# Two-layer adaptive-norm block: bidirectional gated linear attention, Fourier mixing, MLPs

A Trainium2 kernel in Tile, and a series of changes to it. Each change is traced through the code, then its result is given.

The kernel runs 256 tokens of width 2048 through two layers: gated linear attention with a spatial gating branch, then Fourier mixing, each followed by an MLP. Most weights stream in by `nc.sync` DMAs through `load_w`, which splits each into a float32r high part and a low remainder, so that a product with token activations is three TensorE matmuls accumulated in one of eight PSUM banks under tag `ps`. Activations live in 38 `slab` slots, and pools such as `startp`, `gla`, `sgp` and `four` are opened and closed around the phases that use them. The `Ada` object spreads the modulation products over the other work: each `step` adds one weight tile into the single `acc` slot, and `pump` spends a credit on each step. Order comes from the tracked dependencies between tiles and from slot release, which waits for every accessor of the old tile.

## The inputs

The reference program's inputs, by name, type and shape:

~~~text
x: float32 [1, 256, 2048]
c: float32 [1, 2048]
ctx: float32 [1, 256, 2048]
c_ctx: float32 [2048]
w_ada: float32 [2, 2048, 12288]
b_ada: float32 [2, 12288]
norm_gain: float32 [2, 4, 2048]
w_in: float32 [1, 2048, 7168]
w_out: float32 [1, 2048, 2048]
lb_raw: float32 [2, 3, 1024]
hg_norm_gain: float32 [1, 1024]
sg_w: float32 [1, 8, 128, 128]
sg_b: float32 [1, 8, 128]
sg_ln_gain: float32 [1, 1024]
sg_ln_bias: float32 [1, 1024]
w_fourier: float32 [1, 2048, 2048]
w_mlp_in: float32 [2, 2048, 8192]
w_mlp_out: float32 [2, 8192, 2048]
~~~

## The kernel

This version passes the check below.

~~~python
from contextlib import ExitStack
import concourse.bass as bass
import concourse.tile as tile
from concourse import bass_utils, mybir
from concourse.masks import make_identity
from concourse._compat import with_exitstack
F32 = mybir.dt.float32
F32R = mybir.dt.float32r
U8 = mybir.dt.uint8
AF = mybir.ActivationFunctionType
ALU = mybir.AluOpType
AX = mybir.AxisListType
P = 128
D = 2048
KT = 16
T = 256
EPS = 1e-6
NPAIR = 4
QSCALE = 128.0 ** -0.5
FFG = 8
@with_exitstack
def block_kernel(ctx: ExitStack, tc: tile.TileContext, a: dict, out: bass.AP, taps=None):
    nc = tc.nc
    PSUM = bass.MemoryType.PSUM
    cp = ctx.enter_context(tc.tile_pool(name="cp", bufs=1))
    sm = ctx.enter_context(tc.tile_pool(name="sm", bufs=4))
    wp = ctx.enter_context(tc.tile_pool(name="wp", bufs=2))
    ap_ = ctx.enter_context(tc.tile_pool(name="adap", bufs=2))
    sl = ctx.enter_context(tc.tile_pool(name="slab", bufs=38))
    pp = ctx.enter_context(tc.tile_pool(name="psum", bufs=8, space=PSUM))
    def ps():
        t = pp.tile([P, 512], F32, name="ps", tag="ps")
        return t
    def slab(dt=F32):
        t = sl.tile([P, 512], dt, name="slab", tag="slab")
        return t
    def mm(o, l, r, start, stop):
        nc.tensor.matmul(o, l, r, start=start, stop=stop, skip_group_check=True)
    def split(hi, lo, src):
        nc.scalar.copy(hi, src)
        nc.vector.tensor_sub(lo, src, hi.bitcast(F32))
    def load_w(src):
        n = src.shape[1]
        raw = wp.tile([P, D], F32, name="wr", tag="wr", bufs=2)
        nc.sync.dma_start(raw[:, :n], src)
        hi = wp.tile([P, D], F32R, name="wh", tag="wh")
        lo = wp.tile([P, D], F32R, name="wl", tag="wl")
        split(hi[:, :n], lo[:, :n], raw[:, :n])
        return hi, lo
    ident = cp.tile([P, P], F32, name="ident")
    make_identity(nc, ident)
    ones = cp.tile([P, P], F32, name="ones")
    nc.vector.memset(ones, 1.0)
    epsb = cp.tile([P, 1], F32, name="epsb")
    nc.vector.memset(epsb, EPS)
    masks = cp.tile([P, 8, P], U8, name="masks")
    vecT = cp.tile([P, 120], F32, name="vecT")
    gainT = cp.tile([P, 2, 4, KT], F32, name="gainT")
    vraw = sm.tile([P, P], F32, name="vraw", bufs=1)
    nc.sync.dma_start(vraw[:120], a["vecs"])
    graw = sm.tile([P, P], F32, name="graw", bufs=1)
    nc.sync.dma_start(graw, a["gains"])
    mraw = wp.tile([P, D], F32, name="wr", tag="wr", bufs=2)
    nc.sync.dma_start(mraw[:, :1024], a["masks"])
    nc.vector.tensor_copy(masks.rearrange("p a b -> p (a b)"), mraw[:, :1024])
    t0 = ps()
    nc.tensor.transpose(t0[:, :120], vraw[:120], ident[:120, :120])
    nc.scalar.copy(vecT, t0[:, :120])
    t1 = ps()
    nc.tensor.transpose(t1[:, :P], graw, ident)
    nc.scalar.copy(gainT.rearrange("p a b c -> p (a b c)"), t1[:, :P])
    sc = cp.tile([P, 2, KT], F32, name="sc")
    nc.scalar.activation(sc.rearrange("p a b -> p (a b)"), vecT[:, 0:32], AF.Silu)
    cs = cp.tile([P, KT, 4], F32R, name="cs")
    for s in range(2):
        nc.scalar.copy(cs[:, :, 2 * s], sc[:, s])
        nc.vector.tensor_sub(cs[:, :, 2 * s + 1], sc[:, s], cs[:, :, 2 * s].bitcast(F32))
    lbr = vecT[:, 32:80].rearrange("p (d l h) -> p d l h", d=2, l=3)
    lb = cp.tile([P, 2, 8], F32, name="lb")
    oml = cp.tile([P, 2, 8], F32, name="oml")
    lmx = sm.tile([P, 2, 8], F32, name="lmx", bufs=1)
    lex = sm.tile([P, 2, 3, 8], F32, name="lex", bufs=1)
    nc.vector.tensor_tensor(lmx, lbr[:, :, 0], lbr[:, :, 1], ALU.max)
    nc.vector.tensor_tensor(lmx, lmx, lbr[:, :, 2], ALU.max)
    for l in range(3):
        nc.vector.tensor_sub(lex[:, :, l], lbr[:, :, l], lmx)
    nc.scalar.activation(lex, lex, AF.Exp)
    nc.vector.tensor_add(lmx, lex[:, :, 0], lex[:, :, 1])
    nc.vector.tensor_add(lmx, lmx, lex[:, :, 2])
    nc.vector.reciprocal(lmx, lmx)
    nc.vector.tensor_mul(lb, lex[:, :, 0], lmx)
    nc.vector.tensor_scalar(oml, lb, -1.0, 1.0, ALU.mult, ALU.add)
    hgT = vecT[:, 80:88]
    b0T = vecT[:, 88:120]
    def rstd_of(ss, n):
        v = sm.tile([P, 1], F32, name="rv")
        nc.vector.tensor_scalar(v, ss, 1.0 / n, EPS, ALU.mult, ALU.add)
        s = sm.tile([P, 1], F32, name="rs")
        nc.scalar.activation(s, v, AF.Sqrt)
        r = sm.tile([P, 1], F32, name="rr")
        nc.vector.reciprocal(r, s)
        e = sm.tile([P, 1], F32, name="re")
        nc.vector.scalar_tensor_tensor(e, r, r, v, ALU.mult, ALU.mult)
        nc.vector.tensor_scalar(e, e, -0.5, 1.5, ALU.mult, ALU.add)
        r2 = sm.tile([P, 1], F32, name="rr2")
        nc.vector.tensor_mul(r2, r, e)
        return r2
    class Ada:
        order = [(0, 3), (0, 4), (0, 2), (1, 0), (1, 1), (1, 3), (1, 4), (0, 5), (1, 2), (1, 5)]
        def __init__(self):
            self.pos = 0
            self.kt = 0
            self.acc = None
            self.done = {}
            self.credit = 0.0
        def step(self):
            if self.pos >= len(self.order):
                return
            l, c = self.order[self.pos]
            if self.kt == 0:
                self.acc = ap_.tile([P, D], F32, name="acc", tag="acc", bufs=1)
                nc.gpsimd.memset(self.acc, 0.0)
                nc.sync.dma_start(self.acc[0:1, :], a["b_ada"][l:l + 1, c * D:(c + 1) * D])
            k = self.kt
            raw = ap_.tile([P, D], F32, name="ar", tag="ar")
            nc.sync.dma_start(raw, a["w_ada"][l, k * P:(k + 1) * P, c * D:(c + 1) * D])
            nc.vector.scalar_tensor_tensor(self.acc, raw, sc[:, 0, k:k + 1], self.acc, ALU.mult, ALU.add)
            self.kt += 1
            if self.kt == KT:
                self.kt = 0
                self.pos += 1
                if c in (2, 5):
                    self.done[(l, c)] = self.acc
                else:
                    self.finish_cols(l, c)
        def finish_cols(self, l, c):
            r = cp.tile([P, KT], F32, name=f"mod_{l}_{c}")
            for b in range(4):
                t = ps()
                for i in range(4):
                    j = 4 * b + i
                    nc.tensor.transpose(t[:, i * P:(i + 1) * P], self.acc[:, j * P:(j + 1) * P], ident)
                nc.vector.reduce_sum(r[:, 4 * b:4 * b + 4], t.rearrange("p (i q) -> p i q", i=4), axis=AX.X)
            if c in (1, 4):
                g = gainT[:, l, 0 if c == 1 else 2]
                nc.vector.scalar_tensor_tensor(r, r, 1.0, g, ALU.add, ALU.mult)
            self.done[(l, c)] = r
        def gate(self, l, c, dst):
            acc = self.done[(l, c)]
            gb = ap_.tile([P, D], F32, name="ar", tag="ar")
            row = l * 4 + (1 if c == 2 else 3)
            nc.sync.dma_start(gb, a["gain_rows"][row:row + 1, :].broadcast_to([P, D]))
            for b in range(4):
                t = ps()
                s = slice(b * 512, (b + 1) * 512)
                mm(t, ones, acc[:, s], True, True)
                nc.vector.tensor_mul(dst[:, s], gb[:, s], t)
        def pump(self, rate, upto):
            self.credit += rate
            while self.credit >= 1.0:
                self.credit -= 1.0
                if self.pos < upto:
                    self.step()
        def drain(self, upto):
            while self.pos < upto:
                self.step()
    ada = Ada()
    sp = tc.tile_pool(name="startp", bufs=KT)
    st_pool = sp.__enter__()
    yT = [st_pool.tile([P, 2, T], F32, name="yT", tag="yT") for _ in range(KT)]
    def prep(src, which, tok):
        raw = ap_.tile([P, D], F32, name="ar", tag="ar")
        nc.sync.dma_start(raw, src[tok * P:(tok + 1) * P, :])
        junk = ap_.tile([P, D], F32, name="acc", tag="acc", bufs=1)
        ss = sm.tile([P, 1], F32, name="ss")
        nc.scalar.activation(junk, raw, AF.Square, accum_out=ss)
        r = rstd_of(ss, D)
        nc.vector.tensor_scalar_mul(raw, raw, r)
        for b in range(4):
            t = ps()
            for i in range(4):
                j = 4 * b + i
                nc.tensor.transpose(t[:, i * P:(i + 1) * P], raw[:, j * P:(j + 1) * P], ident)
            for i in range(4):
                nc.any.tensor_copy(yT[4 * b + i][:, which, tok * P:(tok + 1) * P], t[:, i * P:(i + 1) * P])
    hL = []
    hC = []
    pair0 = [None] * 6
    def stage(j):
        rows = ps()
        for kq in range(4):
            hi, lo = load_w(a["ada_s"][j, kq])
            for k in range(4):
                kt = 4 * kq + k
                for wi, w in enumerate((hi, lo)):
                    mm(rows[0:4, :], cs[:, kt], w[:, k * 512:(k + 1) * 512],
                       kt == 0 and wi == 0, kt == KT - 1 and wi == 1)
        rsb = sm.tile([4, 512], F32, name="rsb", bufs=2)
        nc.scalar.copy(rsb, rows[0:4, :])
        tp = ps()
        for i in range(4):
            nc.tensor.transpose(tp[:, 4 * i:4 * i + 4], rsb[:, i * P:(i + 1) * P], ident[0:4, 0:4])
        cols = sm.tile([P, 4, 2, 2], F32, name="cols", bufs=2)
        nc.scalar.copy(cols.rearrange("p a b c -> p (a b c)"), tp[:, 0:16])
        mod = sm.tile([P, 2, 2, 2], F32, name="mod", bufs=2)
        nc.vector.tensor_add(mod.rearrange("p a b c -> p (a b) c"), cols[:, :, :, 0], cols[:, :, :, 1])
        for c in range(2):
            bb = b0T[:, 16 * c + 2 * j:16 * c + 2 * j + 2]
            for s in range(2):
                nc.vector.tensor_add(mod[:, c, :, s], mod[:, c, :, s], bb)
        for s in range(2):
            nc.vector.scalar_tensor_tensor(mod[:, 1, :, s], mod[:, 1, :, s], 1.0,
                                           gainT[:, 0, 0, 2 * j:2 * j + 2], ALU.add, ALU.mult)
        for i in range(2):
            kt = 2 * j + i
            y = yT[kt]
            for s, lst in ((0, hL), (1, hC)):
                h = slab(F32R)
                hh = st_pool.tile([P, T], F32, name="hh", tag="hh", bufs=2)
                nc.scalar.activation(hh, y[:, s], AF.Identity, bias=mod[:, 0, i, s:s + 1],
                                     scale=mod[:, 1, i, s:s + 1])
                split(h[:, 0:T], h[:, T:2 * T], hh)
                lst.append(h)
        hi, lo = load_w(a["w_in0"][j])
        if j == 0:
            for b in range(6):
                pair0[b] = ps()
        for i in range(2):
            kt = 2 * j + i
            first, last = kt == 0, kt == KT - 1
            for cb in range(8):
                ws = slice(i * 1024 + cb * P, i * 1024 + (cb + 1) * P)
                if cb < 4:
                    bank = pair0[cb]
                    mm3(bank[:, 0:T], hi[:, ws], lo[:, ws], hL[kt], first, last)
                    mm3(bank[:, T:2 * T], hi[:, ws], lo[:, ws], hC[kt], False, last)
                else:
                    bank = pair0[4 + (cb - 4) // 2]
                    half = (cb - 4) % 2
                    mm3(bank[:, half * T:(half + 1) * T], hi[:, ws], lo[:, ws], hL[kt],
                        first and half == 0, last)
    def mm3(o, whi, wlo, h, start, stop):
        mm(o, whi, h[:, 0:T], start, False)
        mm(o, whi, h[:, T:2 * T], False, False)
        mm(o, wlo, h[:, 0:T], False, stop)
    for tok in range(2):
        prep(a["x"], 0, tok)
    for tok in range(2):
        prep(a["ctx"], 1, tok)
    for j in range(8):
        stage(j)
    sp.__exit__(None, None, None)
    gpool_cm = tc.tile_pool(name="gla", bufs=1)
    gp = gpool_cm.__enter__()
    def gt(tag, bufs, dt=F32, n=512):
        t = gp.tile([P, n], dt, name=tag, tag=tag, bufs=bufs)
        return t
    zc = cp.tile([P, 1], F32, name="zc")
    nc.vector.memset(zc, 0.0)
    rate1 = [0.62]
    def proj_T(src, banks, with_ctx):
        hi, lo = load_w(src)
        for kt in range(KT):
            ws = slice(kt * P, (kt + 1) * P)
            first, last = kt == 0, kt == KT - 1
            mm3(banks[0], hi[:, ws], lo[:, ws], hL[kt], first, last)
            if with_ctx:
                mm3(banks[1], hi[:, ws], lo[:, ws], hC[kt], False, last)
        ada.pump(rate1[0], 3)
    class Pair:
        pass
    def evac_f(st, bank, j, d, head):
        sg = gt("sg", 2)
        nc.scalar.activation(sg, bank, AF.Sigmoid)
        fl = st.F[d][:, j * T:(j + 1) * T]
        kl = st.K[d][:, j * T:(j + 1) * T]
        lbc, omc = lb[:, d, head:head + 1], oml[:, d, head:head + 1]
        nc.vector.tensor_scalar(fl, sg[:, 0:T], omc, lbc, ALU.mult, ALU.add)
        nc.scalar.activation(kl, fl, AF.Copy, bias=1.0, scale=-1.0)
        fc = gt("fc", 1, n=T + 1)
        if d == 0:
            nc.vector.tensor_scalar(fc[:, 0:T], sg[:, T:2 * T], omc, lbc, ALU.mult, ALU.add)
            nc.vector.memset(fc[:, T:T + 1], 1.0)
            nc.scalar.activation(sg[:, 0:T], fc[:, 0:T], AF.Copy, bias=1.0, scale=-1.0)
            nc.vector.tensor_tensor_scan(sg[:, T:2 * T][:, ::-1], fc[:, 1:T + 1][:, ::-1],
                                         zc.broadcast_to([P, T]), 1.0, ALU.mult, ALU.add)
        else:
            nc.vector.tensor_scalar(fc[:, 1:T + 1], sg[:, T:2 * T], omc, lbc, ALU.mult, ALU.add)
            nc.vector.memset(fc[:, 0:1], 1.0)
            nc.scalar.activation(sg[:, 0:T], fc[:, 1:T + 1], AF.Copy, bias=1.0, scale=-1.0)
            nc.vector.tensor_tensor_scan(sg[:, T:2 * T], fc[:, 0:T],
                                         zc.broadcast_to([P, T]), 1.0, ALU.mult, ALU.add)
        kc = gt("kc", 1, n=T)
        nc.vector.tensor_mul(kc, sg[:, 0:T], sg[:, T:2 * T])
        if j == 0:
            st.kTps[d] = ps()
        for s in range(2):
            nc.tensor.transpose(st.kTps[d][:, (2 * j + s) * P:(2 * j + s + 1) * P], kc[:, s * P:(s + 1) * P], ident)
        if j == 1:
            st.kT[d] = gt("kT", 2)
            nc.scalar.copy(st.kT[d], st.kTps[d])
    def pair_project(p):
        st = Pair()
        st.F = [gt("F", 3), gt("F", 3)]
        st.K = [gt("K", 3), gt("K", 3)]
        st.kTps = [None, None]
        st.kT = [None, None]
        st.q = gt("q", 1)
        st.g = gt("g", 1)
        for d in range(2):
            for j in range(2):
                if p == 0:
                    bank = pair0[2 * d + j]
                else:
                    bank = ps()
                    proj_T(a["w_inT"][p - 1, 2 * d + j], (bank[:, 0:T], bank[:, T:2 * T]), True)
                evac_f(st, bank, j, d, 2 * p + j)
        for which in range(2):
            if p == 0:
                bank = pair0[4 + which]
            else:
                bank = ps()
                for j in range(2):
                    hi, lo = load_w(a["w_inT"][p - 1, 4 + 2 * which + j])
                    for kt in range(KT):
                        ws = slice(kt * P, (kt + 1) * P)
                        mm3(bank[:, j * T:(j + 1) * T], hi[:, ws], lo[:, ws], hL[kt],
                            kt == 0 and j == 0, kt == KT - 1)
                    ada.pump(rate1[0], 3)
            nc.scalar.activation(st.q if which == 0 else st.g, bank, AF.Silu)
        nc.vector.tensor_scalar_mul(st.q, st.q, QSCALE)
        vb = [ps(), ps()]
        for kh in range(2):
            hi, lo = load_w(a["w_ini"][p, kh])
            for k in range(8):
                kt = 8 * kh + k
                ws = slice(k * T, (k + 1) * T)
                for s, h in ((0, hL[kt]), (1, hC[kt])):
                    for t in range(2):
                        o = vb[s][:, t * T:(t + 1) * T]
                        tk3(o, h, t, hi[:, ws], lo[:, ws], kt == 0 and t == 0, kt == KT - 1)
            ada.pump(rate1[0], 3)
        st.v = gt("v", 2)
        nc.scalar.copy(st.v, vb[0])
        vc = gt("vc", 1)
        nc.scalar.copy(vc, vb[1])
        sps = ps()
        for d in range(2):
            for j in range(2):
                for s in range(2):
                    mm(sps[:, (2 * d + j) * P:(2 * d + j + 1) * P],
                       st.kT[d][:, (2 * j + s) * P:(2 * j + s + 1) * P],
                       vc[:, s * T + j * P:s * T + (j + 1) * P], d == 0 and j == 0 and s == 0, s == 1)
        st.S = gt("S", 1)
        nc.scalar.copy(st.S, sps)
        return st
    def tk3(o, h, t, whi, wlo, start, stop):
        hh = h[:, t * P:(t + 1) * P]
        hl = h[:, T + t * P:T + (t + 1) * P]
        mm(o, hh, whi, start, False)
        mm(o, hh, wlo, False, False)
        mm(o, hl, whi, False, stop)
    mix = [None] * KT
    def gla(p, st):
        Ff, Fb = st.F
        KF, KB = st.K
        SC = gp.tile([P, 2, 2, T], F32, name="SC", tag="SC", bufs=1)
        SC4 = SC.rearrange("p h s (u t) -> p h (s u) t", u=2)
        Kt = gt("Kt", 1)
        Qt = gt("Qt", 1)
        QF = gt("QF", 1)
        nc.vector.tensor_add(Kt, KF, KB)
        nc.vector.tensor_mul(QF, st.q, Ff)
        def scores(K_, Q_):
            t = ps()
            for j in range(2):
                for s in range(2):
                    c = slice(j * T + s * P, j * T + (s + 1) * P)
                    mm(t[:, (2 * j + s) * P:(2 * j + s + 1) * P], K_[:, c], Q_[:, c], True, True)
            return t.rearrange("p (h s t) -> p h s t", h=2, s=2)
        t = scores(Kt, st.q)
        nc.scalar.copy(SC4[:, :, 0:4:3], t)
        QB = gt("QB", 1)
        nc.vector.tensor_mul(QB, st.q, Fb)
        B = 1
        lev = 0
        while B <= 64:
            def v(x):
                return x.rearrange("p (n u b) -> p n u b", u=2, b=B)
            Kt = gt("Kt", 1)
            Qt = gt("Qt", 1)
            nc.scalar.copy(v(Kt)[:, :, 0], v(KF)[:, :, 0])
            nc.scalar.copy(v(Kt)[:, :, 1], v(KB)[:, :, 1])
            nc.scalar.copy(v(Qt)[:, :, 0], v(QB)[:, :, 0])
            nc.scalar.copy(v(Qt)[:, :, 1], v(QF)[:, :, 1])
            t = scores(Kt, Qt)
            mk = masks[:, lev, None, None, :].broadcast_to([P, 2, 2, P])
            for j in range(2):
                nc.vector.copy_predicated(SC4[:, j, 0:4:3], masks[:, lev, None, :].broadcast_to([P, 2, P]), t[:, j])
            grow(v, Ff, Fb, KF, KB, QF, QB, B, True)
            B *= 2
            lev += 1
        t = ps()
        for j in range(2):
            a0 = slice(j * T, j * T + P)
            a1 = slice(j * T + P, (j + 1) * T)
            mm(t[:, (2 * j) * P:(2 * j + 1) * P], KF[:, a0], QF[:, a1], True, True)
            mm(t[:, (2 * j + 1) * P:(2 * j + 2) * P], KB[:, a1], QB[:, a0], True, True)
        nc.scalar.copy(SC4[:, :, 1:3], t.rearrange("p (h s t) -> p h s t", h=2, s=2))
        grow(lambda x: x.rearrange("p (n u b) -> p n u b", u=2, b=P), Ff, Fb, KF, KB, QF, QB, P, False)
        o = ps()
        for j in range(2):
            oj = o[:, j * T:(j + 1) * T]
            for s in range(2):
                mm(oj, st.v[:, s * T + j * P:s * T + (j + 1) * P], SC[:, j, s], j == 0 and s == 0, False)
            mm(oj, st.S[:, j * P:(j + 1) * P], QF[:, j * T:(j + 1) * T], False, False)
            mm(oj, st.S[:, (2 + j) * P:(3 + j) * P], QB[:, j * T:(j + 1) * T], False, True)
        sq = gt("ot", 1)
        nc.scalar.activation(sq, o, AF.Square)
        ss = ps()
        mm(ss, ones, sq, True, True)
        rs = gt("ot", 1)
        nc.scalar.activation(rs, ss, AF.Sqrt, bias=epsb, scale=1.0 / P)
        nc.vector.reciprocal(rs, rs)
        nc.vector.tensor_mul(rs, rs, st.g)
        for j in range(2):
            c = slice(j * T, (j + 1) * T)
            ot = gt("oo", 1, n=T)
            nc.vector.scalar_tensor_tensor(ot, o[:, c], hgT[:, 2 * p + j:2 * p + j + 1], rs[:, c], ALU.mult, ALU.mult)
            m = slab(F32R)
            split(m[:, 0:T], m[:, T:2 * T], ot)
            mix[2 * p + j] = m
    def grow(v, Ff, Fb, KF, KB, QF, QB, B, keep):
        n = 512 // (2 * B)
        f = v(Ff)
        b = v(Fb)
        def bc(x):
            return x.broadcast_to([P, n, B])
        if keep:
            nc.vector.tensor_mul(v(KF)[:, :, 0], v(KF)[:, :, 0], bc(f[:, :, 1, 0:1]))
            nc.vector.tensor_mul(v(KB)[:, :, 1], v(KB)[:, :, 1], bc(b[:, :, 0, 0:1]))
        nc.vector.tensor_mul(v(QF)[:, :, 1], v(QF)[:, :, 1], bc(f[:, :, 0, 0:1]))
        nc.vector.tensor_mul(v(QB)[:, :, 0], v(QB)[:, :, 0], bc(b[:, :, 1, 0:1]))
        if keep:
            nc.vector.tensor_mul(f[:, :, 0, 0], f[:, :, 0, 0], f[:, :, 1, 0])
            nc.vector.tensor_mul(b[:, :, 0, 0], b[:, :, 0, 0], b[:, :, 1, 0])
    for p in range(NPAIR):
        st = pair_project(p)
        gla(p, st)
    gpool_cm.__exit__(None, None, None)
    spool_cm = tc.tile_pool(name="sgp", bufs=1)
    gp = spool_cm.__enter__()
    lng = gt("lng", 2, n=1024)
    nc.sync.dma_start(lng, a["sg_ln"][0:1, :].broadcast_to([P, 1024]))
    lnb = gt("lng", 2, n=1024)
    nc.sync.dma_start(lnb, a["sg_ln"][1:2, :].broadcast_to([P, 1024]))
    swT = gt("swT", 1, n=1024)
    nc.sync.dma_start(swT, a["sg_wT"])
    sbr = gp.tile([1, 8, T], F32, name="sbr")
    for n in range(2):
        nc.sync.dma_start(sbr[:, :, n * P:(n + 1) * P], a["sg_b"])
    vt = [gt("vt", 2, n=1024) for _ in range(2)]
    for nb in range(2):
        b = [ps(), ps()]
        for kq in range(4):
            hi, lo = load_w(a["w_inv"][nb, kq])
            for k in range(4):
                kt = 4 * kq + k
                for t in range(2):
                    tk3(b[t], hL[kt], t, hi[:, k * 512:(k + 1) * 512], lo[:, k * 512:(k + 1) * 512],
                        kt == 0, kt == KT - 1)
            ada.pump(rate1[0], 3)
        for t in range(2):
            nc.scalar.activation(vt[t][:, nb * 512:(nb + 1) * 512], b[t], AF.Gelu_apprx_tanh)
    for t in range(2):
        bs = sm.tile([P, 2, 6], F32, name="bs", bufs=2)
        for nb in range(2):
            nc.vector.bn_stats(bs[:, nb], vt[t][:, nb * 512:(nb + 1) * 512])
        mv = sm.tile([P, 2], F32, name="mv", bufs=2)
        nc.vector.bn_aggr(mv, bs.rearrange("p a b -> p (a b)"))
        r = rstd_of(mv[:, 1:2], 1.0)
        nc.vector.tensor_scalar(vt[t], vt[t], mv[:, 0:1], r, ALU.subtract, ALU.mult)
        nc.vector.tensor_mul(vt[t], vt[t], lng)
        nc.vector.tensor_add(vt[t], vt[t], lnb)
    for g in range(8):
        ub = ps()
        proj_T(a["w_inu"][g], (ub[:, 0:T],), False)
        u = gt("u", 2, n=T)
        nc.scalar.activation(u, ub[:, 0:T], AF.Gelu_apprx_tanh)
        mx = ps()
        for n in range(2):
            mm(mx[:, n * P:(n + 1) * P], vt[n][:, g * P:(g + 1) * P], swT[:, g * P:(g + 1) * P], n == 0, False)
        mm(mx[:, 0:T], ones[0:1, :], sbr[:, g], False, True)
        nc.vector.tensor_mul(u, u, mx[:, 0:T])
        m = slab(F32R)
        split(m[:, 0:T], m[:, T:2 * T], u)
        mix[8 + g] = m
    spool_cm.__exit__(None, None, None)
    rp = ctx.enter_context(tc.tile_pool(name="rp", bufs=2))
    x = [[slab() for _ in range(4)] for _ in range(2)]
    y = [[None] * 4 for _ in range(2)]
    ssp = [None, None]
    def tokens_product(lhs, w, with_pump, order=None):
        for t in range(2):
            ssp[t] = sm.tile([P, 4], F32, name="ssp", bufs=4)
        for nb in range(4):
            b = [ps(), ps()]
            for kq in range(4):
                hi, lo = load_w(w[nb, kq])
                for k in range(4):
                    kt = 4 * kq + k
                    for t in range(2):
                        c = slice(k * 512, (k + 1) * 512)
                        tk3(b[t], lhs[kt], t, hi[:, c], lo[:, c], kt == 0, kt == KT - 1)
                with_pump()
            for t in range(2):
                y[t][nb] = slab()
                nc.scalar.copy(y[t][nb], b[t])
                junk = rp.tile([P, 512], F32, name="junk", tag="junk")
                nc.scalar.activation(junk, b[t], AF.Square, accum_out=ssp[t][:, nb:nb + 1])
    def post_norm(t, gate):
        s = sm.tile([P, 1], F32, name="ss")
        nc.vector.reduce_sum(s, ssp[t], axis=AX.X)
        r = rstd_of(s, D)
        sx = sm.tile([P, 4], F32, name="ssx", bufs=4)
        for nb in range(4):
            c = slice(nb * 512, (nb + 1) * 512)
            nc.vector.scalar_tensor_tensor(y[t][nb], y[t][nb], r, gate[:, c], ALU.mult, ALU.mult)
            nc.vector.tensor_add(x[t][nb], x[t][nb], y[t][nb])
            junk = rp.tile([P, 512], F32, name="junk", tag="junk")
            nc.scalar.activation(junk, x[t][nb], AF.Square, accum_out=sx[:, nb:nb + 1])
        return sx
    def pre_norm(t, sx, A, B, h):
        s = sm.tile([P, 1], F32, name="ss")
        nc.vector.reduce_sum(s, sx, axis=AX.X)
        r = rstd_of(s, D)
        for nb in range(4):
            xs = rp.tile([P, 512], F32, name="xs", tag="xs")
            nc.vector.tensor_scalar_mul(xs, x[t][nb], r)
            tp = ps()
            for i in range(4):
                nc.tensor.transpose(tp[:, i * P:(i + 1) * P], xs[:, i * P:(i + 1) * P], ident)
            hh = rp.tile([P, 512], F32, name="hh", tag="hh")
            for i in range(4):
                kt = 4 * nb + i
                c = slice(i * P, (i + 1) * P)
                nc.scalar.activation(hh[:, c], tp[:, c], AF.Identity, bias=B[:, kt:kt + 1], scale=A[:, kt:kt + 1])
            for i in range(4):
                kt = 4 * nb + i
                c = slice(i * P, (i + 1) * P)
                hi = h[kt][:, t * P:(t + 1) * P]
                nc.vector.tensor_copy(hi, hh[:, c])
                nc.vector.tensor_sub(h[kt][:, T + t * P:T + (t + 1) * P], hh[:, c], hi.bitcast(F32))
    def residual(l, c, next_mods):
        gate = rp.tile([P, D], F32, name="gate", tag="gate", bufs=1)
        ada.gate(l, c, gate)
        h = None
        if next_mods is not None:
            h = [slab(F32R) for _ in range(KT)]
        for t in range(2):
            sx = post_norm(t, gate)
            if h is not None:
                pre_norm(t, sx, ada.done[next_mods[1]], ada.done[next_mods[0]], h)
        return h
    def load_x():
        for t in range(2):
            for nb in range(4):
                nc.sync.dma_start(x[t][nb], a["x"][t * P:(t + 1) * P, nb * 512:(nb + 1) * 512])
    load_x()
    tokens_product(mix, a["w_out"], lambda: ada.pump(rate1[0], 3))
    ada.drain(3)
    h = residual(0, 2, ((0, 3), (0, 4)))
    def mlp(l, h, rate, upto):
        pool_cm = tc.tile_pool(name=f"mlp{l}", bufs=12)
        hp = pool_cm.__enter__()
        tiles = {}
        def up(f2):
            bank = ps()
            for j in range(2):
                hi, lo = load_w(a["w1"][l, 2 * f2 + j])
                for kt in range(KT):
                    ws = slice(kt * P, (kt + 1) * P)
                    mm3(bank[:, j * T:(j + 1) * T], hi[:, ws], lo[:, ws], h[kt], j == 0 and kt == 0, kt == KT - 1)
                ada.pump(rate, upto)
            r = rp.tile([P, 512], F32, name="hh", tag="hh")
            nc.scalar.activation(r, bank, AF.Relu)
            nc.scalar.activation(r, r, AF.Square)
            tl = hp.tile([P, 2, 2, T], F32R, name="h1", tag="h1", bufs=6)
            rv = r.rearrange("p (j t) -> p j t", j=2)
            nc.scalar.copy(tl[:, :, 0], rv)
            nc.vector.tensor_sub(tl[:, :, 1], rv, tl[:, :, 0].bitcast(F32))
            tiles[f2] = tl
        def down(g):
            for nb in range(4):
                b = [ps(), ps()]
                for kh in range(2):
                    hi, lo = load_w(a["w2"][l, g, nb, kh])
                    for k in range(4):
                        f = 4 * kh + k
                        tl = tiles[4 * g + f // 2][:, f % 2].rearrange("p u t -> p (u t)")
                        c = slice(k * 512, (k + 1) * 512)
                        for t in range(2):
                            tk3(b[t], tl, t, hi[:, c], lo[:, c], f == 0, f == 7)
                    ada.pump(rate, upto)
                for t in range(2):
                    if g == 0:
                        y[t][nb] = slab()
                        nc.scalar.copy(y[t][nb], b[t])
                    else:
                        nc.vector.tensor_add(y[t][nb], y[t][nb], b[t])
                    if g == 7:
                        junk = rp.tile([P, 512], F32, name="junk", tag="junk")
                        nc.scalar.activation(junk, y[t][nb], AF.Square, accum_out=ssp[t][:, nb:nb + 1])
        for t in range(2):
            ssp[t] = sm.tile([P, 4], F32, name="ssp", bufs=4)
        for f2 in range(4):
            up(f2)
        for g in range(8):
            if g < 7:
                up(4 * g + 4)
            down(g)
            if g < 7:
                for f2 in range(4 * g + 5, 4 * g + 8):
                    up(f2)
        pool_cm.__exit__(None, None, None)
    mlp(0, h, 0.64, 8)
    ada.drain(8)
    h = residual(0, 5, ((1, 0), (1, 1)))
    fpool_cm = tc.tile_pool(name="four", bufs=2)
    fp = fpool_cm.__enter__()
    dhi, dlo = load_w(a["dft512"])
    chi, clo = load_w(a["dft256"])
    fmix = [None] * KT
    U = []
    for g in range(4):
        uu = []
        for t in range(2):
            b = ps()
            for k in range(4):
                kt = 4 * g + k
                c = slice(k * 512, (k + 1) * 512)
                tk3(b, h[kt], t, dhi[:, c], dlo[:, c], k == 0, k == 3)
            ur = fp.tile([P, 640], F32, name="ur", tag="ur")
            nc.scalar.copy(ur[:, 0:512], b)
            nc.vector.tensor_copy(ur[:, 512:513], ur[:, 256:257])
            nc.vector.tensor_copy(ur[:, 513:640], ur[:, 1:128])
            nc.vector.memset(ur[:, 256:257], 0.0)
            uh = fp.tile([P, 640], F32R, name="uh", tag="uh", bufs=4)
            ul = fp.tile([P, 640], F32R, name="ul", tag="ul", bufs=4)
            split(uh, ul, ur)
            uu.append((uh, ul))
        U.append(uu)
        def second(o, col, which, start):
            for t in range(2):
                uh, ul = uu[t]
                cc = slice(col, col + P)
                wc = slice((which * 2 + t) * T, (which * 2 + t + 1) * T)
                st_ = start and t == 0
                mm(o, uh[:, cc], chi[:, wc], st_, False)
                mm(o, uh[:, cc], clo[:, wc], False, False)
                mm(o, ul[:, cc], chi[:, wc], False, t == 1)
        for m in range(2):
            b = ps()
            second(b[:, 0:T], m * P, 0, True)
            second(b[:, T:2 * T], 256 + m * P, 1, False)
            qs = rp.tile([P, 512], F32, name="hh", tag="hh")
            nc.scalar.copy(qs[:, 0:T], b[:, T:2 * T])
            yy = rp.tile([P, 512], F32, name="xs", tag="xs")
            nc.vector.tensor_sub(yy[:, 0:T], b[:, 0:T], qs[:, 0:T])
            if m == 1:
                nc.vector.tensor_add(yy[:, T:2 * T], b[:, 0:T], qs[:, 0:T])
            else:
                b2 = ps()
                second(b2[:, 0:T], 512, 0, True)
                nc.vector.tensor_add(yy[:, T:2 * T], b2[:, 0:T], qs[:, 0:T])
            for u in range(2):
                tl = slab(F32R)
                split(tl[:, 0:T], tl[:, T:2 * T], yy[:, u * T:(u + 1) * T])
                fmix[4 * g + 2 * m + u] = tl
    tokens_product(fmix, a["w_f"], lambda: ada.pump(1.0, 9))
    ada.drain(9)
    fpool_cm.__exit__(None, None, None)
    h = residual(1, 2, ((1, 3), (1, 4)))
    mlp(1, h, 0.15, 10)
    ada.drain(10)
    residual(1, 5, None)
    for t in range(2):
        for nb in range(4):
            nc.sync.dma_start(out[t * P:(t + 1) * P, nb * 512:(nb + 1) * 512], x[t][nb])
def _layout(inputs):
    import numpy as np
    g = {k: np.asarray(v) for k, v in inputs.items()}
    f = np.ascontiguousarray
    arr = {}
    arr["x"] = f(g["x"][0])
    arr["ctx"] = f(g["ctx"][0])
    arr["vecs"] = f(np.concatenate([
        g["c"].reshape(16, P), g["c_ctx"].reshape(16, P), g["lb_raw"].reshape(48, P),
        g["hg_norm_gain"].reshape(8, P), g["b_ada"][0, :4096].reshape(32, P)], 0))
    arr["gains"] = f(g["norm_gain"].reshape(P, P))
    arr["gain_rows"] = f(g["norm_gain"].reshape(8, D))
    arr["b_ada"] = f(g["b_ada"])
    arr["w_ada"] = f(g["w_ada"])
    s = g["w_ada"][0][:, :4096].reshape(4, 4, P, 2, 8, 256)
    arr["ada_s"] = f(s.transpose(4, 0, 2, 1, 3, 5)).reshape(8, 4, P, D)
    w = g["w_in"][0]
    seg = {n: w[:, i * 1024:(i + 1) * 1024] for i, n in enumerate(("ff", "fb", "i", "q", "g", "u", "v"))}
    pairs = []
    for p in range(4):
        pairs.append(np.concatenate([seg[n][:, p * 256:(p + 1) * 256] for n in ("ff", "fb", "q", "g")], 1))
    arr["w_in0"] = f(pairs[0].reshape(8, 2, P, 1024).transpose(0, 2, 1, 3)).reshape(8, P, D)
    arr["w_inT"] = f(np.stack([q.reshape(16, P, 8, P).transpose(2, 1, 0, 3) for q in pairs[1:]])).reshape(3, 8, P, D)
    arr["w_ini"] = f(seg["i"].reshape(2, 8, P, 4, 256).transpose(3, 0, 2, 1, 4)).reshape(4, 2, P, D)
    arr["w_inu"] = f(seg["u"].reshape(16, P, 8, P).transpose(2, 1, 0, 3)).reshape(8, P, D)
    arr["w_inv"] = f(seg["v"].reshape(4, 4, P, 2, 512).transpose(3, 0, 2, 1, 4)).reshape(2, 4, P, D)
    arr["sg_wT"] = f(g["sg_w"][0].transpose(2, 0, 1)).reshape(P, 1024)
    arr["sg_b"] = f(g["sg_b"][0]).reshape(1, 8, P)
    arr["sg_ln"] = f(np.concatenate([g["sg_ln_gain"], g["sg_ln_bias"]], 0))
    arr["w_out"] = f(g["w_out"][0].reshape(4, 4, P, 4, 512).transpose(3, 0, 2, 1, 4)).reshape(4, 4, P, D)
    rows = []
    for gr in range(4):
        for m in range(2):
            lo = np.arange(m * P, (m + 1) * P)
            hi = 512 - lo
            if m == 0:
                hi[0] = 256
            rows.append(gr * 512 + lo)
            rows.append(gr * 512 + hi)
    wf = g["w_fourier"][0][np.concatenate(rows)]
    arr["w_f"] = f(wf.reshape(4, 4, P, 4, 512).transpose(3, 0, 2, 1, 4)).reshape(4, 4, P, D)
    arr["w1"] = f(g["w_mlp_in"].reshape(2, 16, P, 64, P).transpose(0, 3, 2, 1, 4)).reshape(2, 64, P, D)
    arr["w2"] = f(g["w_mlp_out"].reshape(2, 8, 2, 4, P, 4, 512).transpose(0, 1, 5, 2, 4, 3, 6)).reshape(2, 8, 4, 2, P, D)
    s_ = np.arange(P)[:, None]
    t_ = np.arange(P)[None, :]
    arr["masks"] = f(np.stack([((s_ // (2 * b)) == (t_ // (2 * b))) & ((s_ // b) != (t_ // b))
                               for b in (1, 2, 4, 8, 16, 32, 64, 128)], 1).astype(np.float32)).reshape(P, 1024)
    ch = np.arange(512)[:, None].astype(np.float64)
    m = np.arange(256)[None, :]
    ang = 2 * np.pi * ((ch * m) % 512) / 512
    sn = np.sin(ang)
    sn[:, 0] = np.cos(np.pi * np.arange(512))
    d5 = (np.concatenate([np.cos(ang), sn], 1) / np.sqrt(512.0)).astype(np.float32)
    arr["dft512"] = f(d5.reshape(4, P, 512).transpose(1, 0, 2)).reshape(P, D)
    l = np.arange(256)
    ang = 2 * np.pi * ((l[:, None] * l[None, :]) % 256) / 256
    cs = (np.stack([np.cos(ang), np.sin(ang)]) / 16.0).astype(np.float32)
    arr["dft256"] = f(cs.reshape(2, 2, P, 256).transpose(2, 0, 1, 3)).reshape(P, 1024)
    return arr
def kernel(**inputs):
    import concourse.bacc as _bacc
    from concourse.bass_utils import run_bass_kernel_spmd as _run
    arr = _layout(inputs)
    nc = _bacc.Bacc("TRN2", target_bir_lowering=False, num_devices=1)
    arrays, args = {}, {}
    for name, v in arr.items():
        arrays[f"in_{name}_dram"] = v
        args[name] = nc.dram_tensor(f"in_{name}_dram", v.shape, mybir.dt.from_np(v.dtype), kind="ExternalInput").ap()
    out = nc.dram_tensor("out_0_dram", (T, D), F32, kind="ExternalOutput").ap()
    with tile.TileContext(nc) as tc:
        block_kernel(tc, args, out)
    r = _run(nc, [arrays], core_ids=[0])
    return r.results[0]["out_0_dram"].reshape(1, T, D)
~~~

## The check

Each version is built for the chip and then run in the instruction-level simulator with its race detector on. The run must end, and the outputs must be finite and agree with the reference within bounds. A version can fail by a data race (a PSUM bank conflict among them), a semaphore race, a deadlock, NaN or inf, wrong values, a read of memory that it has not written, or a refusal by the build. The simulator fills memory that was never written with NaN and refuses most reads of bytes that still belong to an earlier tile. Tile gives a tile its slot at its first write; tiles of one tag take their slots in the order in which the code first writes them, while other ready work may be reordered; a deadlock over slots is found when the kernel is built.

## Change 1, to the kernel above

~~~diff
--- before.py
+++ after.py
@@ -56,7 +56,7 @@
     masks = cp.tile([P, 8, P], U8, name="masks")
     vecT = cp.tile([P, 120], F32, name="vecT")
     gainT = cp.tile([P, 2, 4, KT], F32, name="gainT")
-    vraw = sm.tile([P, P], F32, name="vraw", bufs=1)
+    vraw = sm.tile([P, P], F32, name="vraw", bufs=2)
     nc.sync.dma_start(vraw[:120], a["vecs"])
     graw = sm.tile([P, P], F32, name="graw", bufs=1)
     nc.sync.dma_start(graw, a["gains"])
~~~

The change gives the `vraw` tile in the `sm` pool two slots instead of one, leaving its DMA and its transpose as they were. Two things are to be checked: whether the SBUF pools open together still fit in a partition with the extra `vraw` slot, and whether the transpose into `t0` reads only rows of `vraw` that the DMA wrote.

With the extra slot, and with each slot padded to 32 bytes, the long-lived pools hold per partition: `cp` 4,000 bytes, `sm` 7,296 (`vraw` now 2 × 512), `wp` 6 × 8,192, `adap` 3 × 8,192 and `slab` 38 × 2,048, together 162,848. `startp` closes before `gla` opens. The tags of `gla` take 21 slots of 2,048, 4,096 for `SC`, 1,024 each for `kc` and `oo`, and 1,056 for `fc`, which is 50,208. The sum is 213,056. The Trainium skill's page "SBUF — State Buffer" gives 224 KiB active less 16 KiB of DMA scratch, or 212,992 bytes. `gla` does not fit, by 64 bytes even on that figure.

For the transpose, `arr["vecs"]` concatenates 16 + 16 + 48 + 8 + 32 = 120 rows. The DMA writes `vraw[:120]`, and the transpose reads `vraw[:120]` against `ident[:120, :120]`, so every row read was written. The tile is requested once, so the second slot is never filled, yet its 512 bytes are reserved and leave `gla` without room.

Verdict: the build refuses it.

Result: the version was refused by the build.

~~~text
ValueError: Not enough space for pool "gla" with 49.03125 kb per partition, max_allocated=0 in MemoryType.SB. There was 48.8125 kb per partition left
  Pool allocated at kernel.py:254
  line 760, in kernel: block_kernel(tc, args, out)
~~~

## Change 2, to the kernel above

~~~diff
--- before.py
+++ after.py
@@ -60,9 +60,7 @@
     nc.sync.dma_start(vraw[:120], a["vecs"])
     graw = sm.tile([P, P], F32, name="graw", bufs=1)
     nc.sync.dma_start(graw, a["gains"])
-    mraw = wp.tile([P, D], F32, name="wr", tag="wr", bufs=2)
-    nc.sync.dma_start(mraw[:, :1024], a["masks"])
-    nc.vector.tensor_copy(masks.rearrange("p a b -> p (a b)"), mraw[:, :1024])
+    nc.sync.dma_start(masks, a["masks"])
     t0 = ps()
     nc.tensor.transpose(t0[:, :120], vraw[:120], ident[:120, :120])
     nc.scalar.copy(vecT, t0[:, :120])
@@ -623,7 +621,7 @@
                 for f2 in range(4 * g + 5, 4 * g + 8):
                     up(f2)
         pool_cm.__exit__(None, None, None)
-    mlp(0, h, 0.64, 8)
+    mlp(0, h, 0.7, 9)
     ada.drain(8)
     h = residual(0, 5, ((1, 0), (1, 1)))
     fpool_cm = tc.tile_pool(name="four", bufs=2)
@@ -733,7 +731,7 @@
     s_ = np.arange(P)[:, None]
     t_ = np.arange(P)[None, :]
     arr["masks"] = f(np.stack([((s_ // (2 * b)) == (t_ // (2 * b))) & ((s_ // b) != (t_ // b))
-                               for b in (1, 2, 4, 8, 16, 32, 64, 128)], 1).astype(np.float32)).reshape(P, 1024)
+                               for b in (1, 2, 4, 8, 16, 32, 64, 128)], 1).astype(np.uint8))
     ch = np.arange(512)[:, None].astype(np.float64)
     m = np.arange(256)[None, :]
     ang = 2 * np.pi * ((ch * m) % 512) / 512
~~~

The change loads `masks` directly as uint8 from a three-dimensional host array and lets the first `mlp` pump `ada` at rate 0.7 up to position 9. Two things are to be checked: whether the DMA into `masks` matches `a["masks"]` in shape and dtype, and whether the single `acc` slot can pass to block (1, 2) while `gate(0, 5)` still gets its sums.

`np.stack` along axis 1 joins eight 128 × 128 arrays into [128, 8, 128], `astype(np.uint8)` makes them bytes, and no reshape follows. The tile is `cp.tile([P, 8, P], U8, name="masks")`. Shape and dtype agree, so the `nc.sync` transfer casts nothing and fills all 1,024 bytes per partition, of which `copy_predicated` reads the first 896.

Before the first `mlp`, 64 pumps at 0.62 leave 0.68 credit. Its 128 pumps, 64 in `up` and 64 in `down`, add 89.6, so 90 steps run: 80 finish positions 3 to 7, and 10 belong to (1, 2). The new `memset` is thus traced before `gate(0, 5)`, but the `acc` slot is released only after every accessor of the old tile, including the gate's four matmuls. Those read only `ones` and the old tile kept in `self.done`, and they take four of eight `ps` banks, so all four issue without `gb`. The slot then passes on, ten `ar` tiles drain through two slots, `gb` follows, and `tensor_mul` frees the banks.

Verdict: it passes the check.

Result: the version passed the check.

## Change 3, to the kernel above

~~~diff
--- before.py
+++ after.py
@@ -56,7 +56,7 @@
     masks = cp.tile([P, 8, P], U8, name="masks")
     vecT = cp.tile([P, 120], F32, name="vecT")
     gainT = cp.tile([P, 2, 4, KT], F32, name="gainT")
-    vraw = sm.tile([P, P], F32, name="vraw", bufs=1)
+    vraw = sm.tile([P, P], F32, name="vraw", bufs=2)
     nc.sync.dma_start(vraw[:120], a["vecs"])
     graw = sm.tile([P, P], F32, name="graw", bufs=1)
     nc.sync.dma_start(graw, a["gains"])
@@ -733,7 +733,7 @@
     s_ = np.arange(P)[:, None]
     t_ = np.arange(P)[None, :]
     arr["masks"] = f(np.stack([((s_ // (2 * b)) == (t_ // (2 * b))) & ((s_ // b) != (t_ // b))
-                               for b in (1, 2, 4, 8, 16, 32, 64, 128)], 1).astype(np.float32)).reshape(P, 1024)
+                               for b in (1, 2, 4, 8, 16, 32, 64, 128)], 1).astype(np.uint8))
     ch = np.arange(512)[:, None].astype(np.float64)
     m = np.arange(256)[None, :]
     ang = 2 * np.pi * ((ch * m) % 512) / 512
~~~

The change gives `vraw` two slots and makes the host array `masks` a three-dimensional uint8 array, leaving the kernel's load through `mraw` as it was. Two things are to be checked: whether the `nc.sync` DMA from `a["masks"]` into `mraw[:, :1024]` has matching shapes and dtypes, and whether the SBUF pools still fit with the second `vraw` slot.

The eight 128 × 128 masks are stacked on axis 1 and made `np.uint8`, and `mybir.dt.from_np(v.dtype)` gives the DRAM tensor that dtype, with shape [128, 8, 128]. The destination `mraw[:, :1024]` is a slice of an F32 tile. Both sides name 1,024 elements per partition, one as 8 × 128 and one flat, but a source element has 1 byte and a destination element 4, so the transfer has to cast. It is issued by `nc.sync`. The Trainium skill's page "DMA: Bandwidth & Descriptors" ties a cast during DMA to GpSimd's software descriptors and says that this is enforced at build time. The line `nc.sync.dma_start(mraw[:, :1024], a["masks"])` is refused as it is traced.

The second `vraw` slot raises `sm` from 6,784 to 7,296 bytes. The long-lived pools then hold 162,848, and `gla` adds 50,208, making 213,056 against about 212,800 usable bytes. This is a second fault, but `gla` is opened long after this line, so the DMA is met first.

Verdict: the build refuses it.

Result: the version was refused by the build.

~~~text
ValueError: only gpsimd can initiate dmas that cast (dtypes that differ, or float32r to float32r), but attempted to cast in_=AP(tensor=DRamTensorHandle(name='in_masks_dram', shape=VecI64([128, 8, 128]), dtype=dt.uint8, base_partition=0, manual_sbuf_range=None, manual_base_name=None, donated_from=None), offset=0, ap=[[1024, 128], [128, 8], [1, 128]], const_val=None, runtime_checks=(), dep_tracking_offset=None) to out=AP(tensor=Tile(name='wr_89', shape=VecI64([128, 2048]), dtype=dt.float32, base_partition=0, manual_sbuf_range=None, manual_base_name=None, donated_from=None), offset=0, ap=[[2048, 128], [1, 1024]], const_val=None, runtime_checks=(), dep_tracking_offset=None)
  line 760, in kernel: block_kernel(tc, args, out)
  line 64, in block_kernel: nc.sync.dma_start(mraw[:, :1024], a["masks"])
~~~
